# A change to a kernel

A Trainium2 kernel in raw Bass. Each change is traced through the code before it is run; then its result is given, and at the end why.

## The inputs

From the reference program:

~~~python
D_MODEL = 1024
BATCH = 1
SEQ = 256
DEPTH = 2
DEC_BATCH = 1
DEC_SEQ = 256
PAST_LEN = 128
GLA_HEADS = 4
GLA_DK = 64
GLA_DV = 128
GLA_KW = GLA_HEADS * GLA_DK
GLA_WIDTH = GLA_HEADS * GLA_DV
GLA_GATE_RANK = 16
GLA_GATE_TEMP = 16.0
GLA_CHUNK = 64
HY_WIDTH = D_MODEL - GLA_WIDTH
HY_ORDER = 2
HY_DIRS = 2
HY_SHORT = 3
HY_BANDS = 8
HY_EMB = 1 + 2 * HY_BANDS
HY_FFN = 64
HY_N_FILT = HY_ORDER * HY_DIRS * HY_WIDTH
HY_FAST_DECAY = 0.3
HY_SLOW_DECAY = 1.5
HY_DECAY_TARGET = 1e-2
D_FF = -(-8 * D_MODEL // (3 * 256)) * 256
NORM_EPS = 1e-6
IN_SIZES = (GLA_KW, GLA_KW, GLA_WIDTH, GLA_WIDTH, 2 * GLA_GATE_RANK, (HY_ORDER + 1) * HY_WIDTH)
IN_WIDTH = sum(IN_SIZES)
kernel_name = "hybrid_gla_hyena_encoder"
_drawn_inputs = setup_inputs
def setup_inputs(seed: int = 0) -> dict:
    key = jax.random.key(seed)
    keys = jax.random.split(key, 26)
    def nrm(i, shape, scale):
        return scale * jax.random.normal(keys[i], shape, jnp.float32)
    L = DEPTH
    return {
        'x_prompt': nrm(0, (BATCH, SEQ, D_MODEL), 1.0),
        'x_sample': nrm(1, (DEC_BATCH, DEC_SEQ, D_MODEL), 1.0),
        'norm_mix': 1.0 + nrm(2, (L, D_MODEL), 0.02),
        'w_in': nrm(3, (L, D_MODEL, IN_WIDTH), D_MODEL ** -0.5),
        'gla_wg_f': nrm(4, (L, GLA_GATE_RANK, GLA_KW), GLA_GATE_RANK ** -0.5),
        'gla_bg_f': nrm(5, (L, GLA_KW), 0.1),
        'gla_wg_b': nrm(6, (L, GLA_GATE_RANK, GLA_KW), GLA_GATE_RANK ** -0.5),
        'gla_bg_b': nrm(7, (L, GLA_KW), 0.1),
        'gla_norm': 1.0 + nrm(8, (L, GLA_DV), 0.02),
        'hy_conv_w': nrm(9, (L, HY_SHORT, (HY_ORDER + 1) * HY_WIDTH), 0.5),
        'hy_conv_b': nrm(10, (L, (HY_ORDER + 1) * HY_WIDTH), 0.02),
        'hy_w1': nrm(11, (L, HY_EMB, HY_FFN), HY_EMB ** -0.5),
        'hy_b1': nrm(12, (L, HY_FFN), 0.1),
        'hy_freq1': 1.0 + nrm(13, (L, HY_FFN), 0.02),
        'hy_w2': nrm(14, (L, HY_FFN, HY_FFN), HY_FFN ** -0.5),
        'hy_b2': nrm(15, (L, HY_FFN), 0.1),
        'hy_freq2': 1.0 + nrm(16, (L, HY_FFN), 0.02),
        'hy_w3': nrm(17, (L, HY_FFN, HY_N_FILT), 0.01),
        'hy_skip': nrm(18, (L, HY_ORDER, HY_WIDTH), 0.1),
        'hy_norm': 1.0 + nrm(19, (L, HY_WIDTH), 0.02),
        'w_out': nrm(20, (L, D_MODEL, D_MODEL), D_MODEL ** -0.5),
        'norm_ffn': 1.0 + nrm(21, (L, D_MODEL), 0.02),
        'w_gate': nrm(22, (L, D_MODEL, D_FF), D_MODEL ** -0.5),
        'w_up': nrm(23, (L, D_MODEL, D_FF), D_MODEL ** -0.5),
        'w_down': nrm(24, (L, D_FF, D_MODEL), D_FF ** -0.5),
        'norm_final': 1.0 + nrm(25, (D_MODEL,), 0.02),
    }
def setup_inputs(seed=0):
    import zlib
    import numpy as np
    out = dict(_drawn_inputs(seed))
    spreads = {}
    factors = {'gla_bg_f': 3.488,
     'gla_bg_b': 3.5,
     'gla_norm': 5.228,
     'hy_freq1': 3.156,
     'hy_freq2': 2.682,
     'hy_norm': 2.991,
     'norm_ffn': 2.913,
     'norm_final': 2.812}
    for name, (base, spread) in spreads.items():
        noise = np.random.default_rng([zlib.crc32(name.encode()), seed]).standard_normal(out[name].shape)
        drawn = base * np.exp(spread * noise) if base else spread * noise
        out[name] = jnp.asarray(drawn.astype(out[name].dtype))
    for name, factor in factors.items():
        out[name] = (out[name] * factor).astype(out[name].dtype)
    return out
~~~

## The kernel

This version passes the check below. Parts that the changes do not touch are left out, as marked.

~~~python
import math
from contextlib import ExitStack
import numpy as np
import concourse.bass as bass
from concourse import mybir
F32 = mybir.dt.float32
F32R = mybir.dt.float32r
U8 = mybir.dt.uint8
ALU = mybir.AluOpType
ACT = mybir.ActivationFunctionType
P = 128
D_MODEL, SEQ, NSEQ, DEPTH = 1024, 256, 2, 2
TOK = SEQ * NSEQ
HEADS, DK, DV, RANK, TEMP = 4, 64, 128, 16, 16.0
HY, ORDERS = 512, 2
EMB, FFN_HY = 17, 64
D_FF = 2816
EPS = 1e-6
KT = D_MODEL // P
FT = D_FF // P
CT = HY // P
TT = TOK // P
HALF = D_MODEL // 2
U_GLR = 0
U_OUT = 25
U_FFN = U_OUT + KT
U_DOWN = U_FFN + 2 * FT
UNITS = U_DOWN + FT
RING, RAW = 3, 2
KINDS = (("glr", 0), ("q", 0), ("q", 1), ("k", 0), ("k", 1), ("v", 0), ("hv", 0), ("hv", 1), ("hv", 2), ("hv", 3),
         ("v", 1), ("x1", 0), ("x1", 1), ("x1", 2), ("x1", 3), ("v", 2), ("v", 3),
         ("x2", 0), ("x2", 1), ("x2", 2), ("x2", 3), ("r", 0), ("r", 1), ("r", 2), ("r", 3))
BRANCH = {"hv": 0, "x1": CT, "x2": 2 * CT}
EVACS = [sum(k in ("q", "k", "v", "r") for k, _ in KINDS[:t + 1]) for t in range(U_OUT)]
CONVS = [sum(k in BRANCH for k, _ in KINDS[:t + 1]) for t in range(U_OUT)]
GROUP = 3
OUT_BANKS = ((2, 3), (4, 5), (0, 1), (6, 7))
DOWN_BANKS = ((6, 7), (0, 1), (2, 3), (4, 5))
START_BANKS = ((2, 3), (4, 5), (2, 3), (4, 5))
FREE_BANKS = (0, 1, 6, 7)
LEVELS = (128, 64, 32, 16, 8, 4, 2, 1)
MASKED = (16, 8, 4, 2, 1)
STEPS = ((0,), (1, 2, 3), (4, 5), (6, 7))
STEP_OF = (0, 1, 1, 1, 2, 2, 3, 3)
FACT = 6
LA, LC = 2, 4
V_AT = {(6, 0): 0, (11, 1): 1, (16, 0): 2, (17, 0): 3}
T_AT = {(10, 0): 0, (12, 0): 1, (16, 1): 2, (19, 1): 3}
D_AT = {(10, 1): 0, (11, 0): 1, (15, 0): 2, (15, 1): 3, (18, 1): 4, (19, 0): 5, (21, 0): 6, (21, 1): 7}
B_AT = {(13, 0): 0, (14, 1): 1, (17, 1): 2, (18, 0): 3, (20, 0): 4, (20, 1): 5, (22, 1): 6, (23, 0): 7}
C_CW = 0
C_CB = C_CW + 3 * 12
C_GN = C_CB + 12
C_BG = C_GN + 1
C_HN = C_BG + HEADS
# ... lines 56 to 59 left out
C_Z = C_F2 + 1
C_MISC = C_Z + HEADS * P
# ... lines 62 to 64 left out
N_PAR = C_W3 + ORDERS * HY
SKIP_ROW = 64
K_ID = 0
K_FEAT = K_ID + P + P // 2
K_DFT = K_FEAT + SEQ
K_INV = K_DFT + 4 * 2 * P
K_WIN = K_INV + 4 * SEQ
N_CST = K_WIN + 2 * HY
COMPS = 4
F_NET1, F_NET2, F_W3A, F_W3B = 5, 8, 11, 14
class Signal:
    def __init__(self, sem, per_layer):
        self.sem, self.per_layer = sem, per_layer
    def at(self, L, n):
        return L * self.per_layer + n
class Steps:
    def __init__(self, sem):
        self.sem, self.n = sem, 0
    def next(self):
        self.n += 1
        return self.n
def build(nc, x_d, units_d, par_d, cst_d, mask_d, gain_d, y_d):
    with ExitStack() as ctx:
        base = (nc.sbuf_base + 63) // 64 * 64
        place = [base]
        def sb(name, cols, dt=F32, at=None):
            size = cols * (1 if dt == U8 else 4)
            off = at
            if at is None:
                off = place[0]
                place[0] += (size + 31) // 32 * 32
            return nc.alloc_sbuf_tensor_at(name, [P, cols], dt, offset=off)
        def sem(name):
            return ctx.enter_context(nc.semaphore(name))
# ... lines 99 to 106 left out
        par = sb("par", N_PAR)
# ... lines 108 to 116 left out
        prod = sb("prod", 2 * HY, at=xs_at + 8 * HY)[:, :].rearrange("p (r c) -> p r c", r=2)
        sq = sb("sq", 2 * D_MODEL, at=xs_at)[:, :].rearrange("p (s c t) -> p s c t", s=NSEQ, c=CT)
        sg = sb("sg", 2 * TOK, at=xs_at)[:, :].rearrange("p (r t) -> p r t", r=2)
        hid = sb("hid", 2 * TOK, at=xs_at + 8 * TOK)[:, :].rearrange("p (r t) -> p r t", r=2)
# ... lines 121 to 124 left out
        cum_at = place[0]
        cum = sb("cum", HEADS * TOK)[:, :].rearrange("p (h t) -> p h t", h=HEADS)
        bt = sb("bt", HEADS * TOK)[:, :].rearrange("p (h t) -> p h t", h=HEADS)
        ring_at = place[0]
        ring = sb("ring", FACT * TOK)[:, :].rearrange("p (r t) -> p r t", r=FACT)
        amat = sb("amat", 4 * SEQ)[:, :].rearrange("p (k s j i) -> p k s j i", k=2, s=NSEQ, j=2)
        vt_at = place[0]
        v_tok = sb("v_tok", HEADS * TOK)[:, :].rearrange("p (h t c) -> p h t c", h=HEADS, t=TT)
# ... lines 133 to 150 left out
        zlog = u[:, 0:HEADS]
        zneg = v_tok.rearrange("p h t c -> p h (t c)")
        silu_r = kf[:, 0]
        rstd = kf[:, 1, 0]
# ... lines 155 to 159 left out
        mask_f = sb("mask_f", 2 * len(MASKED) * P, at=vt_at)[:, :]
        u_seq = u.rearrange("p c (s t) -> p c s t", s=NSEQ)
        ident = cst[:, K_ID:K_ID + P]
        feat = cst[0:EMB, K_FEAT:K_FEAT + SEQ]
# ... lines 164 to 167 left out
        ps = ctx.enter_context(nc.psum_tensor("ps", [P, 8, TOK], F32))
        def norm_banks(b):
            return START_BANKS if b == 0 else OUT_BANKS if b % 2 else DOWN_BANKS
        s_x = [sem(f"s_x{tt}") for tt in range(TT)]
        s_id, s_win, s_dft, s_inv, s_mask = sem("s_id"), sem("s_win"), sem("s_dft"), sem("s_inv"), sem("s_mask")
# ... lines 173 to 207 left out
        kfc = Signal(sem("s_kfc"), 8)
        zp = Signal(sem("s_zp"), 4)
        zabs = Signal(sem("s_zabs"), 4)
        zln = Signal(sem("s_zln"), 4)
        zmin = Signal(sem("s_zmin"), 4)
        scan = Signal(sem("s_scan"), 4)
        btd = Signal(sem("s_btd"), 4)
        evac = Signal(sem("s_evac"), 12)
        mid = Signal(sem("s_mid"), 12)
# ... lines 217 to 241 left out
        def lvl(h, l):
            return h * len(LEVELS) + l
        def step_at(n):
            return divmod(n, len(STEPS)) if 0 <= n < HEADS * len(STEPS) else None
        def split(t, s):
            return t.rearrange("p (n e s) -> p n e s", e=2, s=s)
        def half(n):
            return slice(HALF * n, HALF * n + HALF)
        def tok(tt):
            return slice(P * tt, P * tt + P)
        block = ctx.enter_context(nc.Block())
        @block.sync
        def _(sp):
            def load_unit(g):
                if g >= RAW:
                    sp.wait_ge(s_lo, g - RAW + 1)
                sp.dma_start(w_raw[:, g % RAW], units_d[g]).then_inc(s_raw[g % RAW], 16)
# ... lines 259 to 287 left out
        def _(act):
            def hi_unit(g):
                if g >= DEPTH * UNITS:
                    return
                act.wait_ge(s_raw[g % RAW], (g // RAW + 1) * 16)
                if g >= RING:
                    act.wait_ge(s_unit, g - RING + 1)
                nc.scalar.activation(w_hi[:, g % RING], w_raw[:, g % RAW], ACT.Copy).then_inc(s_hi, 1)
            def x_square(b, tt):
                for n in range(2):
                    if b == 0:
                        act.wait_ge(s_x[tt], 16)
                        junk = g12[:, D_MODEL * tt + HALF * n:D_MODEL * tt + HALF * n + HALF]
                    else:
                        act.wait_ge(xres.sem, xres.at(b - 1, 2 * tt + n + 1))
                        junk = ps[:, norm_banks(b)[tt][n], :]
                    nc.scalar.activation(junk, x[:, tt, half(n)], ACT.Square,
                                         accum_out=ss[:, 2 * tt + n:2 * tt + n + 1]).then_inc(xsq.sem, 1)
            def x_root(b, tt):
                act.wait_ge(xpre.sem, xpre.at(b, tt + 1))
                act.wait_ge(xsq.sem, xsq.at(b, 2 * tt + 2))
                nc.scalar.activation(rs[:, tt:tt + 1], ss[:, 2 * tt + 1:2 * tt + 2], ACT.Sqrt,
                                     bias=rs[:, TT + tt:TT + tt + 1], scale=1.0 / D_MODEL).then_inc(xrt.sem, 1)
            def x_round(b, tt):
                for n in range(2):
                    act.wait_ge(xt.sem, xt.at(b, 2 * tt + n + 1))
                    nc.scalar.activation(h_hi[:, 4 * n:4 * n + 4, tok(tt)],
                                         ps[:, norm_banks(b)[tt][n], :].rearrange("p (k t) -> p k t", k=4),
                                         ACT.Copy).then_inc(xhi.sem, 1)
            def round_tile(L, n):
                act.wait_ge(normed.sem, normed.at(L, n + 1))
                dst, src = (mg_hi[:, n], silu_r[:, n]) if n < HEADS else (mh_hi[:, n - HEADS], u[:, 8 + n - HEADS])
                nc.scalar.activation(dst, src, ACT.Copy).then_inc(ahi.sem, 1)
            def sine_of(L, n, dst, rows):
                act.wait_ge(turned.sem, turned.at(L, n + 1))
                nc.scalar.activation(dst[0:rows, :], arg[0:rows, :], ACT.Sin).then_inc(sine.sem, 1)
            def filter_copy(L, a, b):
                for n in range(a, b):
                    act.wait_ge(kfp.sem, kfp.at(L, n + 1))
                    nc.scalar.activation(kf[:, n // COMPS, n % COMPS], ps[:, 6 + n % 2, :], ACT.Copy)\
                        .then_inc(kfc.sem, 1)
            def gate_logs(L):
                for h in range(HEADS):
                    act.wait_ge(zp.sem, zp.at(L, h + 1))
                    nc.scalar.activation(zlog[:, h], ps[:, 2 + h, :], ACT.Abs,
                                         bias=par[:, C_BG + h:C_BG + h + 1]).then_inc(zabs.sem, 1)
                for h in range(HEADS):
                    act.wait_ge(zabs.sem, zabs.at(L, h + 1))
                    a = acs.next()
                    nc.scalar.activation(zlog[:, h], zlog[:, h], ACT.Exp, scale=-1.0).then_inc(acs.sem, 1)
                return a
            def gate_logs_end(L, a):
                for h in range(HEADS):
                    act.wait_ge(acs.sem, a - (HEADS - 1 - h))
                    nc.scalar.activation(zlog[:, h], zlog[:, h], ACT.Ln, bias=1.0).then_inc(zln.sem, 1)
            def evacuate(L, t):
                b = ps[:, t % 2, :]
                act.wait_ge(s_unit, L * UNITS + t + 1)
                kind, i = KINDS[t]
                if kind == "glr":
                    nc.scalar.activation(glr_t[:, :], b, ACT.Copy).then_inc(glrt.sem, 1)
                elif kind in ("q", "k"):
                    scale, fwd, bwd = (DK ** -0.5, g2, g1) if kind == "q" else (1.0, g1, g2)
                    for n in range(2):
                        h = 2 * i + n
                        rows = slice(DK * n, DK * n + DK)
                        nc.scalar.activation(fwd[0:DK, h], b[rows], ACT.Copy, scale=scale)
                        last = nc.scalar.activation(bwd[DK:P, h], b[rows], ACT.Copy, scale=scale)
                    last.then_inc(evac.sem, 1)
                elif kind == "v":
                    nc.scalar.activation(u[:, 8 + i], b, ACT.Copy).then_inc(evac.sem, 1)
                elif kind == "r":
                    if i == 0:
                        act.wait_ge(prd.sem, prd.at(L, 4))
                    nc.scalar.activation(silu_r[:, i], b, ACT.Silu).then_inc(evac.sem, 1)
                else:
                    c = BRANCH[kind] + i
                    if kind == "x2":
                        act.wait_ge(vtp.sem, vtp.at(L, HEADS))
                    nc.scalar.activation(u[:, c], b, ACT.Identity, bias=par[:, C_CB + c:C_CB + c + 1],
                                         scale=par[:, C_CW + 12 + c:C_CW + 13 + c]).then_inc(mid.sem, 1)
            def factors(L, slot):
                hp = step_at(slot - 4)
                if hp:
                    for l in STEPS[hp[1]]:
                        n = lvl(hp[0], l)
                        act.wait_ge(expo.sem, expo.at(L, n + 1))
                        nc.scalar.activation(ring[:, n % FACT], ring[:, n % FACT], ACT.Exp,
                                             scale=1.0 / TEMP).then_inc(fact.sem, 1)
            def cross_level(L, h):
                act.wait_ge(pair.sem, pair.at(L, 4 * h + 1))
                if h:
                    act.wait_ge(op_.sem, op_.at(L, h))
                nc.scalar.activation(amat[:, 1, :, 0], ps[:, LC, 0:SEQ].rearrange("p (s i) -> p s i", s=NSEQ), ACT.Copy)
                nc.scalar.activation(amat[:, 1, :, 1], ps[:, LC + 1, 0:SEQ].rearrange("p (s i) -> p s i", s=NSEQ),
                                     ACT.Copy).then_inc(cross.sem, 1)
            def big_levels(L, h):
                act.wait_ge(pair.sem, pair.at(L, 4 * h + 2))
                a = acs.next()
                nc.scalar.activation(amat[:, 0].rearrange("p s j i -> p (s j i)"), ps[:, LA, :], ACT.Copy)\
                    .then_inc(acs.sem, 1)
                act.wait_ge(acs.sem, a)
                bw = ps[:, LA + 1, :].rearrange("p (s j i) -> p s j i", s=NSEQ, j=2)
                for rows, cols in ((slice(64, P), slice(0, 64)), (slice(32, 64), slice(0, 32)),
                                   (slice(96, P), slice(64, 96))):
                    last = nc.scalar.activation(amat[rows, 0, :, :, cols], bw[rows, :, :, cols], ACT.Copy)
                last.then_inc(big.sem, 1)
            def v_copy(L, h):
                act.wait_ge(vtp.sem, vtp.at(L, h + 1))
                if h == 0:
                    act.wait_ge(scan.sem, scan.at(L, HEADS))
                nc.scalar.activation(v_tok[:, h].rearrange("p t c -> p (t c)"), ps[:, 6 + h % 2, :],
                                     ACT.Copy).then_inc(vtc.sem, 1)
            def o_copy(L, h):
                act.wait_ge(op_.sem, op_.at(L, h + 1))
                nc.scalar.activation(v_tok[:, h].rearrange("p t c -> p (t c)"), ps[:, LA, :], ACT.Copy)\
                    .then_inc(oc.sem, 1)
                nc.scalar.activation(ps[:, LA, :], ps[:, LA, :], ACT.Square).then_inc(osq.sem, 1)
            def turn_copy(L, i):
                for t in range(2):
                    act.wait_ge(utp.sem, utp.at(L, 2 * i + t + 1))
                    nc.scalar.activation(u_tok[:, t], ps[:, 6 + t, :], ACT.Copy).then_inc(utc.sem, 1)
            def hyena_square(L, s):
                if s == 0:
                    act.wait_ge(gated.sem, gated.at(L, 6))
                    act.wait_ge(ufp.sem, ufp.at(L, 8))
                else:
                    act.wait_ge(gated.sem, gated.at(L, 8))
                    act.wait_ge(yfd.sem, yfd.at(L, 8))
                nc.scalar.activation(sq[:, s], u[:, 8:12, SEQ * s:SEQ * s + SEQ], ACT.Square).then_inc(sqd.sem, 1)
# ... lines 418 to 436 left out
            filter_copy(0, 7, 8)
            x_round(0, 3)
            hi_unit(1)
            for L in range(DEPTH):
                for slot in range(U_OUT):
                    factors(L, slot)
                    hi_unit(L * UNITS + slot + 2)
                    if (slot - 1, 1) in V_AT:
                        v_copy(L, V_AT[slot - 1, 1])
                    if (slot - 1, 1) in T_AT:
                        turn_copy(L, T_AT[slot - 1, 1])
                    for h in range(HEADS):
                        if slot == 4 * h + 5:
                            cross_level(L, h)
                        if slot == 4 * h + 6:
                            big_levels(L, h)
                        if slot == 4 * h + 9:
                            o_copy(L, h)
                    if slot == 21:
                        act.wait_ge(o_ms.sem, o_ms.at(L, 1))
                        nc.scalar.activation(oss[:, :], oss[:, :], ACT.Sqrt).then_inc(o_rms.sem, 1)
                    if slot == 22:
                        hyena_square(L, 0)
                    if slot == 24:
                        hyena_square(L, 1)
                        round_tile(L, 0)
                        round_tile(L, 1)
                    if (slot, 0) in V_AT:
                        v_copy(L, V_AT[slot, 0])
                    if (slot, 0) in T_AT:
                        turn_copy(L, T_AT[slot, 0])
                    if slot == 1:
                        a = gate_logs(L)
                    evacuate(L, slot)
                    if L and slot < 3:
                        filter_copy(L, (3, 5, 7)[slot], (5, 7, 8)[slot])
                    if slot == 1:
                        gate_logs_end(L, a)
                round_tile(L, 2)
                round_tile(L, 3)
                hi_unit(L * UNITS + U_OUT + 2)
                hi_unit(L * UNITS + U_OUT + 3)
                act.wait_ge(hy_inv.sem, hy_inv.at(L, 1))
                nc.scalar.activation(rstd, rstd, ACT.Sqrt).then_inc(hy_rms.sem, 1)
                round_tile(L, 4)
                round_tile(L, 5)
                hi_unit(L * UNITS + U_OUT + 4)
                round_tile(L, 6)
                round_tile(L, 7)
                for k in range(5, KT):
                    hi_unit(L * UNITS + U_OUT + k)
                b, nxt = 2 * L + 1, L * UNITS + U_FFN
                x_square(b, 0)
                x_root(b, 0)
                x_square(b, 1)
                x_root(b, 1)
                x_round(b, 0)
                x_square(b, 2)
                x_root(b, 2)
                x_round(b, 1)
                x_square(b, 3)
                x_root(b, 3)
                hi_unit(nxt)
                x_round(b, 2)
                x_round(b, 3)
                hi_unit(nxt + 1)
                for f in range(FT):
                    g = L * UNITS + U_FFN + 2 * f
                    hi_unit(g + 2)
                    act.wait_ge(s_unit, g + 1)
# ... lines 507 to 510 left out
                    act.wait_ge(hidn.sem, hidn.at(L, f + 1))
                    nc.scalar.activation(hid_hi[:, f], hid[:, f % 2], ACT.Copy).then_inc(hhi.sem, 1)
                    if L + 1 < DEPTH:
                        if f == F_NET1 + 1:
# ... lines 515 to 543 left out
        def _(pool):
            def lo_unit(g):
                if g >= DEPTH * UNITS:
                    return
                pool.wait_ge(s_hi, g + 1)
                nc.gpsimd.tensor_tensor(w_lo[:, g % RING], w_raw[:, g % RAW], w_hi[:, g % RING].bitcast(F32),
                                        ALU.subtract).then_inc(s_lo, 1)
            def rest_tile(L, n):
                pool.wait_ge(ahi.sem, ahi.at(L, n + 1))
                if n < HEADS:
                    lo, src, hi = mg_lo[:, n], silu_r[:, n], mg_hi[:, n]
                else:
                    lo, src, hi = mh_lo[:, n - HEADS], u[:, 8 + n - HEADS], mh_hi[:, n - HEADS]
                nc.gpsimd.tensor_tensor(lo, src, hi.bitcast(F32), ALU.subtract).then_inc(alo.sem, 1)
            def exponents(L, slot):
                hp = step_at(slot - 3)
                if not hp:
                    return
                h, p = hp
                if p == 0:
                    pool.wait_ge(btd.sem, btd.at(L, h + 1))
                for l in STEPS[p]:
                    s, n = LEVELS[l], lvl(h, l)
# ... lines 567 to 569 left out
                    elif l == 4:
                        pool.wait_ge(zp.sem, zp.at(L, HEADS))
                    d, b = split(ring[:, n % FACT], s), split(bt[:, h], s)
                    m = cum[:, h, s - 1:TOK:2 * s].unsqueeze(2).to_broadcast([P, TOK // (2 * s), s])
                    nc.gpsimd.tensor_tensor(d[:, :, 0], m, b[:, :, 0], ALU.subtract)
                    nc.gpsimd.tensor_tensor(d[:, :, 1], b[:, :, 1], m, ALU.subtract).then_inc(expo.sem, 1)
            def sums(L, n):
                pool.wait_ge(prd.sem, prd.at(L, n + 1))
                d = n % 2
                re, im = spec[:, 2 * d], spec[:, 2 * d + 1]
                nc.gpsimd.tensor_tensor(re, re, prod[:, 0], ALU.subtract)
                nc.gpsimd.tensor_tensor(im, im, prod[:, 1], ALU.add).then_inc(yfd.sem, 1)
            nc.gpsimd.memset(ones[:, :], 1.0).then_inc(s_ones, 1)
            lo_unit(0)
# ... lines 584 to 613 left out
        def _(v):
            def x_add(b, tt):
                for n in range(2):
                    if n == 0:
                        v.wait_ge(outp.sem, outp.at(b - 1, tt + 1))
                    nc.vector.tensor_tensor(x[:, tt, half(n)], x[:, tt, half(n)], ps[:, norm_banks(b)[tt][n], :],
                                            ALU.add).then_inc(xres.sem, 1)
            def x_mean(b, tt):
                v.wait_ge(xsq.sem, xsq.at(b, 2 * tt + 1))
                nc.vector.tensor_scalar(rs[:, TT + tt:TT + tt + 1], ss[:, 2 * tt:2 * tt + 1], 1.0 / D_MODEL, EPS,
                                        ALU.mult, ALU.add).then_inc(xpre.sem, 1)
            def x_scale(b, tt):
                v.wait_ge(xrt.sem, xrt.at(b, tt + 1))
# ... lines 627 to 639 left out
            def x_rest(b, tt, n):
                v.wait_ge(xhi.sem, xhi.at(b, 2 * tt + n + 1))
                nc.vector.tensor_tensor(h_lo[:, 4 * n:4 * n + 4, tok(tt)],
                                        ps[:, norm_banks(b)[tt][n], :].rearrange("p (k t) -> p k t", k=4),
                                        h_hi[:, 4 * n:4 * n + 4, tok(tt)].bitcast(F32),
                                        ALU.subtract).then_inc(xlo.sem, 1)
# ... lines 646 to 662 left out
            def reduce_turn(L, n, rows, bank, b, f):
# ... lines 664 to 667 left out
                    v.wait_ge(sine.sem, sine.at(L, n))
                a = dve.next()
                nc.vector.tensor_scalar(t, ps[0:rows, bank, 0:SEQ], par[0:rows, b:b + 1], par[0:rows, f:f + 1],
                                        ALU.add, ALU.mult).then_inc(dve.sem, 1)
                v.wait_ge(dve.sem, a)
                magic = 1.5 * 2.0 ** 23
                a = dve.next()
                nc.vector.tensor_scalar(k, t, 1.0 / (2 * math.pi), magic, ALU.mult, ALU.add).then_inc(dve.sem, 1)
                v.wait_ge(dve.sem, a)
                a = dve.next()
                nc.vector.tensor_scalar(k, k, -magic, None, ALU.add).then_inc(dve.sem, 1)
                v.wait_ge(dve.sem, a)
                for c in TURN_PARTS:
                    a = dve.next()
                    nc.vector.scalar_tensor_tensor(out=t, in0=k, scalar=-c, in1=t, op0=ALU.mult,
                                                   op1=ALU.add).then_inc(dve.sem, 1)
                    v.wait_ge(dve.sem, a)
                nc.vector.tensor_scalar(t, t, PI_BELOW, -PI_BELOW, ALU.min, ALU.max).then_inc(turned.sem, 1)
            def hidden_pair(L):
                v.wait_ge(sine.sem, sine.at(L, 2))
                nc.vector.tensor_copy(hid_b[L][0:FFN_HY, :], hid_a[L][0:FFN_HY, :])
                a = dve.next()
                nc.vector.tensor_scalar(hid_b[L][FFN_HY:P, :], hid_a[L][FFN_HY:P, :], -1.0, None, ALU.mult)\
                    .then_inc(dve.sem, 1)
                v.wait_ge(dve.sem, a)
                nc.vector.memset(hid_a[L][FFN_HY:P, 0:1], 0.0).then_inc(hidab.sem, 1)
            def window(L, o):
                for n in range(4):
                    t, k = divmod(n, 2)
                    v.wait_ge(abp.sem, abp.at(L, 4 * o + n + 1))
                    nc.vector.tensor_tensor(ab[o][:, t, k], ps[:, FREE_BANKS[n], :], win[:, t], ALU.mult)\
                        .then_inc(abw.sem, 1)
            def gate_sums(L, h):
                v.wait_ge(zabs.sem, zabs.at(L, h + 1))
                nc.vector.tensor_scalar(zneg[:, h], ps[:, 2 + h, :], par[:, C_BG + h:C_BG + h + 1], 0.0,
                                        ALU.add, ALU.min).then_inc(zmin.sem, 1)
                v.wait_ge(zln.sem, zln.at(L, h + 1))
                v.wait_ge(zmin.sem, zmin.at(L, h + 1))
                for s in range(NSEQ):
                    cols = slice(SEQ * s, SEQ * s + SEQ)
                    last = nc.vector.tensor_tensor_scan(cum[:, h, cols], zneg[:, h, cols], zlog[:, h, cols],
                                                        0.0, ALU.add, ALU.subtract)
                last.then_inc(scan.sem, 1)
                v.wait_ge(scan.sem, scan.at(L, h + 1))
                b, c = (t[:, h].rearrange("p (s t) -> p s t", s=NSEQ) for t in (bt, cum))
                nc.vector.tensor_copy(b[0:DK], c[0:DK])
                nc.vector.tensor_copy(b[DK:P, :, 1:SEQ], c[DK:P, :, 0:SEQ - 1]).then_inc(btd.sem, 1)
            def scaled(L, slot):
                hp = step_at(slot - 4)
                if not hp:
                    return
                h, p = hp
                if p == 0:
                    v.wait_ge(evac.sem, evac.at(L, EVACS[3 + h // 2]))
                for l in STEPS[p]:
                    s, n = LEVELS[l], lvl(h, l)
                    v.wait_ge(fact.sem, fact.at(L, n + 1))
                    f = split(ring[:, n % FACT], s)
                    nc.vector.tensor_tensor(f[:, :, 0], split(g1[:, h], s)[:, :, 0], f[:, :, 0], ALU.mult)
                    nc.vector.tensor_tensor(f[:, :, 1], split(g2[:, h], s)[:, :, 1], f[:, :, 1], ALU.mult)\
                        .then_inc(xld.sem, 1)
            def put_levels(L, slot):
                hp = step_at(slot - 5)
                if not hp or hp[1] == 0:
                    return
                h, p = hp
                v.wait_ge(pair.sem, pair.at(L, 4 * h + p + 1))
                if p == 1:
                    v.wait_ge(big.sem, big.at(L, h + 1))
                done = 10 * h + (0, 0, 2, 6)[p]
                for l in (3,) if p == 1 else STEPS[p]:
                    for way in range(2):
                        if done:
                            v.wait_ge(put.sem, put.at(L, done))
                        nc.vector.copy_predicated(
                            amat[:, 0].rearrange("p s j i -> p (s j) i"),
                            mask[:, l - 3, way].unsqueeze(1).to_broadcast([P, 4, P]),
                            ps[:, (LC if l % 2 else LA) + way, :].rearrange("p (n c) -> p n c", n=4))\
                            .then_inc(put.sem, 1)
                        done += 1
            def short_conv(L, t):
                kind, i = KINDS[t]
                if kind not in BRANCH:
                    return
                c = BRANCH[kind] + i
                b = ps[:, t % 2, :].rearrange("p (s t) -> p s t", s=NSEQ)
                v.wait_ge(mid.sem, mid.at(L, CONVS[t]))
                a = dve.next()
                nc.vector.scalar_tensor_tensor(out=u_seq[:, c, :, 1:SEQ], in0=b[:, :, 0:SEQ - 1],
                                               scalar=par[:, C_CW + c:C_CW + c + 1], in1=u_seq[:, c, :, 1:SEQ],
                                               op0=ALU.mult, op1=ALU.add).then_inc(dve.sem, 1)
                v.wait_ge(dve.sem, a)
                nc.vector.scalar_tensor_tensor(out=u_seq[:, c, :, 0:SEQ - 1], in0=b[:, :, 1:SEQ],
                                               scalar=par[:, C_CW + 24 + c:C_CW + 25 + c],
                                               in1=u_seq[:, c, :, 0:SEQ - 1],
                                               op0=ALU.mult, op1=ALU.add).then_inc(conv.sem, 1)
            def products(L, n):
                o, d = n // 4, n % 2
                ur, ui = ps[:, 6, :], ps[:, 7, :]
                kr, ki = kf[:, o, 2 * d], kf[:, o, 2 * d + 1]
                v.wait_ge(ufp.sem, ufp.at(L, n + 1))
                if n:
                    v.wait_ge(yfd.sem, yfd.at(L, n))
                nc.vector.tensor_tensor(spec[:, 2 * d], ur, kr, ALU.mult)
                nc.vector.tensor_tensor(prod[:, 0], ui, ki, ALU.mult)
                nc.vector.tensor_tensor(prod[:, 1], ur, ki, ALU.mult)
                nc.vector.tensor_tensor(spec[:, 2 * d + 1], ui, kr, ALU.mult).then_inc(prd.sem, 1)
            def gating(L, n):
                o, s, b = n // 4, n // 2 % 2, n % 2
                v.wait_ge(conv.sem, conv.at(L, CONVS[KINDS.index((("x1", "x2")[o], 2 * b + 1))]))
                v.wait_ge(invp.sem, invp.at(L, n + 1))
                z = u[:, 4 * (o + 1) + 2 * b:4 * (o + 1) + 2 * b + 2, SEQ * s:SEQ * s + SEQ]
                nc.vector.tensor_tensor(z, ps[:, 6 + b, :].rearrange("p (c t) -> p c t", c=2), z, ALU.mult)\
                    .then_inc(gated.sem, 1)
            def o_sum(L, h):
                v.wait_ge(osq.sem, osq.at(L, h + 1))
                nc.vector.tensor_reduce(oss[:, TT * h:TT * h + TT], ps[:, LA, :].rearrange("p (t c) -> p t c", t=TT),
                                        mybir.AxisListType.X, ALU.add).then_inc(osum.sem, 1)
            def o_gate(L, h):
                v.wait_ge(otp.sem, otp.at(L, h + 1))
                v.wait_ge(evac.sem, evac.at(L, EVACS[U_OUT - HEADS + h]))
                nc.vector.scalar_tensor_tensor(out=silu_r[:, h], in0=ps[:, 2 + h, :], scalar=par[:, C_GN:C_GN + 1],
                                               in1=silu_r[:, h], op0=ALU.mult, op1=ALU.mult).then_inc(normed.sem, 1)
            v.wait_ge(s_id, 16)
            v.wait_ge(s_par, 16)
            reduce_turn(0, 0, FFN_HY, 0, C_B1, C_F1)
            reduce_turn(0, 1, P, 1, C_B2, C_F2)
            hidden_pair(0)
            v.wait_ge(s_win, 16)
            window(0, 0)
            window(0, 1)
            norm(0)
            v.wait_ge(s_mask, 16)
            nc.vector.tensor_copy(mask.rearrange("p l d c -> p (l d c)"), mask_f).then_inc(s_pre0, 1)
            v.wait_ge(s_pre0, 1)
            for L in range(DEPTH):
                for slot in range(U_OUT):
                    if (slot - 1, 1) in D_AT:
                        products(L, D_AT[slot - 1, 1])
                    if slot:
                        short_conv(L, slot - 1)
                    if (slot - 1, 1) in B_AT:
                        gating(L, B_AT[slot - 1, 1])
                    scaled(L, slot)
                    put_levels(L, slot)
                    if slot == 2:
                        nc.vector.memset(bt.rearrange("p h (s t) -> p (h s) t", s=NSEQ)[DK:P, :, 0:1], 0.0)
                        for h in range(HEADS):
                            gate_sums(L, h)
                    for h in range(HEADS):
                        if slot == 4 * h + 9:
                            o_sum(L, h)
                    if slot == 21:
                        v.wait_ge(osum.sem, osum.at(L, HEADS))
                        nc.vector.tensor_scalar(oss[:, :], oss[:, :], 1.0 / DV, EPS, ALU.mult, ALU.add)\
                            .then_inc(o_ms.sem, 1)
                    if slot == 22:
                        v.wait_ge(o_rms.sem, o_rms.at(L, 1))
                        a = dve.next()
                        nc.vector.reciprocal(oss[:, :], oss[:, :]).then_inc(dve.sem, 1)
                        v.wait_ge(dve.sem, a)
                        for h in range(HEADS):
                            nc.vector.tensor_tensor(
                                v_tok[:, h], v_tok[:, h],
                                oss[:, TT * h:TT * h + TT].unsqueeze(2).to_broadcast([P, TT, DV]),
                                ALU.mult).then_inc(osc.sem, 1)
                    if slot == 24:
                        o_gate(L, 0)
                        o_gate(L, 1)
                        o_gate(L, 2)
                    if (slot, 0) in D_AT:
                        products(L, D_AT[slot, 0])
                    if (slot, 0) in B_AT:
                        gating(L, B_AT[slot, 0])
                o_gate(L, 3)
                v.wait_ge(stat.sem, stat.at(L, 2))
                nc.vector.tensor_scalar(rstd, ps[:, 6, :], 1.0 / HY, EPS, ALU.mult, ALU.add).then_inc(hy_ms.sem, 1)
                v.wait_ge(hy_ms.sem, hy_ms.at(L, 1))
                nc.vector.reciprocal(rstd, rstd).then_inc(hy_inv.sem, 1)
# ... lines 847 to 873 left out
        def _(pe):
            def passes(bank, g, k, act_hi, act_lo, start, stop):
                out = ps[:, bank, :]
                hi, lo = w_hi[:, g % RING, P * k:P * k + P], w_lo[:, g % RING, P * k:P * k + P]
                nc.tensor.matmul(out, hi, act_hi, start=start, stop=False)
                nc.tensor.matmul(out, hi, act_lo, start=False, stop=False)
                return nc.tensor.matmul(out, lo, act_hi, start=False, stop=stop)
            def rows(banks, g, act_hi, act_lo, start, stop):
                for n in range(2):
                    nc.tensor.matmul(ps[:, banks[n], :], act_hi, w_hi[:, g % RING, half(n)], start=start, stop=False)
                    nc.tensor.matmul(ps[:, banks[n], :], act_hi, w_lo[:, g % RING, half(n)], start=False, stop=False)
                for n in range(2):
                    last = nc.tensor.matmul(ps[:, banks[n], :], act_lo, w_hi[:, g % RING, half(n)], start=False,
                                            stop=stop)
                return last
            def x_turn(b, tt, release=False):
                for k in range(KT):
                    if k % 4 == 0:
                        pe.wait_ge(xsd.sem, xsd.at(b, 2 * tt + k // 4 + 1))
                        if b == 0 and tt >= 2:
                            pe.wait_ge(xlo.sem, xlo.at(b, 2 * (tt - 2) + k // 4 + 1))
                    t = nc.tensor.transpose(ps[:, norm_banks(b)[tt][k // 4], P * (k % 4):P * (k % 4) + P],
                                            xs[:, tt % 2, P * k:P * k + P], ident)
                    if k % 4 == 3:
                        t.then_inc(xt.sem, 1)
                    elif k == 0 and release:
                        t.then_inc(s_unit, 1)
            def net_one(L):
                pe.wait_ge(s_par, 16 * (L + 1))
                nc.tensor.matmul(ps[0:FFN_HY, 0, 0:SEQ], par[0:EMB, C_W1:C_W1 + FFN_HY], feat, start=True,
                                 stop=True).then_inc(net.sem, 1)
            def net_two(L):
                pe.wait_ge(sine.sem, sine.at(L, 1))
                nc.tensor.matmul(ps[:, 1, 0:SEQ], par[0:FFN_HY, C_W2:C_W2 + P], hid1[0:FFN_HY, :],
                                 start=True, stop=True).then_inc(net.sem, 1)
# ... lines 909 to 915 left out
                    elif n == 0:
                        pe.wait_ge(hidab.sem, hidab.at(L, 1))
                    h = (hid_a[L], hid_b[L])[k][:, t * P:(t + 1) * P]
                    last = nc.tensor.matmul(ps[:, FREE_BANKS[n], :], h, w3, start=True, stop=n != 0)
                    if n == 0:
                        last = nc.tensor.matmul(ps[:, FREE_BANKS[0], :], skip_sel, skip, start=False, stop=True)
                    last.then_inc(abp.sem, 1)
            def filter_spectra(L, a, b):
                for n in range(a, b):
                    if n == 0:
                        pe.wait_ge(s_dft, 16)
                        pe.wait_ge(abw.sem, abw.at(L, 8))
                    if n < 2:
                        if L:
                            pe.wait_ge(xlo.sem, xlo.at(2 * L, n + 1))
                    else:
                        pe.wait_ge(kfc.sem, kfc.at(L, n - 1))
                    for t in range(2):
                        last = nc.tensor.matmul(ps[:, 6 + n % 2, :], dft[:, n % COMPS, t], ab[n // COMPS][:, t, n % 2],
                                                start=t == 0, stop=t == 1)
                    last.then_inc(kfp.sem, 1)
            def low_rank_gates(L):
                for h in range(HEADS):
                    if h == 0:
                        pe.wait_ge(glrt.sem, glrt.at(L, 1))
                    nc.tensor.matmul(ps[:, 2 + h, :], par[:, C_Z + P * h:C_Z + P * h + P], glr_t[:, :],
                                     start=True, stop=True).then_inc(zp.sem, 1)
            def level_step(L, h, p):
                pe.wait_ge(xld.sem, xld.at(L, lvl(h, STEPS[p][-1]) + 1))
                ways = [slice(DK * way, DK * way + DK) for way in range(2)]
                if p == 0:
                    if h == 0:
                        pe.wait_ge(scan.sem, scan.at(L, HEADS))
                    else:
                        pe.wait_ge(put.sem, put.at(L, 10 * h))
                    xl = ring[:, lvl(h, 0) % FACT]
                    for q in range(NSEQ):
                        low, up = slice(SEQ * q, SEQ * q + P), slice(SEQ * q + P, SEQ * q + SEQ)
                        for way, rows in enumerate(ways):
                            j, i = (low, up) if way == 0 else (up, low)
                            last = nc.tensor.matmul(ps[:, LC + way, P * q:P * q + P], xl[rows, j], xl[rows, i],
                                                    start=True, stop=True)
                    last.then_inc(pair.sem, 1)
                    return
                if p == 1:
                    if h:
                        pe.wait_ge(osum.sem, osum.at(L, h))
                    for n in range(TT):
                        nc.tensor.matmul(ps[:, LA, P * n:P * n + P], g1[:, h, tok(n)], g2[:, h, tok(n)],
                                         start=True, stop=True)
                    for l in (1, 2):
                        s, xl = LEVELS[l], ring[:, lvl(h, l) % FACT]
                        for q in range(NSEQ):
                            for n in range(SEQ // (2 * s)):
                                low, up = 2 * s * n, 2 * s * n + s
                                for way, rows in enumerate(ways):
                                    j, i = (low, up) if way == 0 else (up, low)
                                    col = SEQ * q + P * (j // P) + i % P
                                    nc.tensor.matmul(ps[j % P:j % P + s, LA + way, col:col + s],
                                                     xl[rows, SEQ * q + j:SEQ * q + j + s],
                                                     xl[rows, SEQ * q + i:SEQ * q + i + s], start=True, stop=True)
                    pe.wait_ge(cross.sem, cross.at(L, h + 1))
                else:
                    pe.wait_ge(put.sem, put.at(L, 10 * h + (0, 0, 2, 6)[p]))
                    pe.wait_ge(big.sem, big.at(L, h + 1))
# ... lines 981 to 987 left out
            def turn_v(L, h):
                t = KINDS.index(("v", h))
                pe.wait_ge(evac.sem, evac.at(L, EVACS[t]))
                if h == 0:
                    pe.wait_ge(kfc.sem, kfc.at(L, 8))
                if h in (1, 2):
                    pe.wait_ge(prd.sem, prd.at(L, 2 * h))
                if h == 3:
                    pe.wait_ge(utc.sem, utc.at(L, 6))
                for n in range(TT):
                    last = nc.tensor.transpose(ps[:, 6 + h % 2, P * n:P * n + P], u[:, 8 + h, tok(n)], ident)
                last.then_inc(vtp.sem, 1)
            def attend(L, h):
                pe.wait_ge(put.sem, put.at(L, 10 * h + 10))
                pe.wait_ge(cross.sem, cross.at(L, h + 1))
                pe.wait_ge(vtc.sem, vtc.at(L, h + 1))
                for s in range(NSEQ):
                    for i in range(2):
                        for j in range(2):
                            last = nc.tensor.matmul(ps[:, LA, P * (2 * s + i):P * (2 * s + i) + P],
                                                    amat[:, int(i != j), s, j], v_tok[:, h, 2 * s + j],
                                                    start=j == 0, stop=j == 1)
                last.then_inc(op_.sem, 1)
            def turn_o(L, h):
                pe.wait_ge(osc.sem, osc.at(L, h + 1))
                for n in range(TT):
                    last = nc.tensor.transpose(ps[:, 2 + h, P * n:P * n + P], v_tok[:, h, n], ident)
                last.then_inc(otp.sem, 1)
# ... lines 1016 to 1056 left out
            def sum_square(L, s):
                pe.wait_ge(sqd.sem, sqd.at(L, s + 1))
                pe.wait_ge(gated.sem, gated.at(L, 7))
                for c in range(CT):
                    last = nc.tensor.matmul(ps[:, 6, SEQ * s:SEQ * s + SEQ], ones[:, :], sq[:, s, c],
                                            start=c == 0, stop=c == CT - 1)
                last.then_inc(stat.sem, 1)
# ... lines 1064 to 1220 left out
TURN_PARTS = (6.28125, 0.0019350051879882812, 3.019916050561733e-07)
PI_BELOW = 3.1415925
def constants():
    t = np.arange(SEQ)
    n = 2 * SEQ
    def angle(f):
        return np.pi * ((t[:, None] * (2 * f[None, :] + 1)) % (2 * n)) / n
    f = np.arange(P)
    dft = np.stack([np.cos(angle(f)), -np.sin(angle(f)), np.cos(angle(f + P)), -np.sin(angle(f + P))])
# ... lines 1230 to 1244 left out
    for l, s in enumerate(MASKED):
        same = j // (2 * s) == i // (2 * s)
        masks[:, l, 0] = same & (j // s % 2 == 0) & (i // s % 2 == 1)
        masks[:, l, 1] = same & (j // s % 2 == 1) & (i // s % 2 == 0)
    return cst, masks.reshape(P, -1)
def columns(v):
    return v.reshape(-1, P).T
def pack_units(a, L):
    def tiles(w):
        return w.reshape(KT, P, -1, P).transpose(2, 1, 0, 3).reshape(-1, P, KT * P)
    w_in = a["w_in"][L]
    first = {"q": 0, "k": 256, "v": 512, "r": 1024, "hv": 1568, "x1": 2080, "x2": 2592}
    cols = [np.tile(w_in[:, 1536:1568], (1, 4)) if kind == "glr" else w_in[:, first[kind] + P * i:first[kind] + P * i + P]
            for kind, i in KINDS]
    gate, up = tiles(a["w_gate"][L]), tiles(a["w_up"][L])
    return np.concatenate([
        tiles(np.concatenate(cols, axis=1)), a["w_out"][L].reshape(KT, P, D_MODEL),
        np.stack([gate, up], axis=1).reshape(-1, P, KT * P), a["w_down"][L].reshape(FT, P, D_MODEL),
    ])
def pack_par(a, L):
    par = np.zeros((P, N_PAR), np.float32)
# ... lines 1266 to 1269 left out
    for h in range(HEADS):
        k = slice(DK * h, DK * h + DK)
        par[0:DK, C_BG + h] = a["gla_bg_f"][L][k]
        par[DK:P, C_BG + h] = a["gla_bg_b"][L][k]
        par[0:RANK, C_Z + P * h:C_Z + P * h + DK] = a["gla_wg_f"][L][:, k]
        par[RANK:2 * RANK, C_Z + P * h + DK:C_Z + P * h + P] = a["gla_wg_b"][L][:, k]
    par[:, C_HN:C_B1] = columns(a["hy_norm"][L])
    par[0:FFN_HY, C_B1] = a["hy_b1"][L]
# ... lines 1278 to 1280 left out
        par[rows, C_B2] = a["hy_b2"][L]
        par[rows, C_F2] = a["hy_freq2"][L]
# ... lines 1283 to 1285 left out
    par[SKIP_ROW, C_MISC:C_W3] = a["hy_skip"][L].reshape(-1)
    return par
def kernel(**inputs):
    import concourse.bacc as bacc
# ... lines 1290 to 1303 left out
    args = [nc.dram_tensor(n, v.shape, mybir.dt.from_np(v.dtype), kind="ExternalInput").ap()
            for n, v in arrays.items()]
    y = nc.dram_tensor("out_y", (TT, P, D_MODEL), F32, kind="ExternalOutput").ap()
    build(nc, *args, y)
    r = run_bass_kernel_spmd(nc, [arrays], core_ids=[0])
    y = r.results[0]["out_y"].reshape(NSEQ, 1, SEQ, D_MODEL)
    return np.ascontiguousarray(y[0]), np.ascontiguousarray(y[1])
~~~

## The check

Each version is built for the chip and then run in the instruction-level simulator with its race detector on. The run must end, and the outputs must be finite and agree with the reference within bounds. A version can fail by a data race, a semaphore race, a deadlock, NaN or inf, wrong values, a read of memory that it has not written, or a refusal by the build. The simulator fills memory that was never written with NaN and refuses most reads of bytes that still belong to an earlier tile.

## Change 1, to the kernel above

~~~diff
--- before.py
+++ after.py
@@ -335,11 +335,14 @@
                     act.wait_ge(zabs.sem, zabs.at(L, h + 1))
                     a = acs.next()
                     nc.scalar.activation(zlog[:, h], zlog[:, h], ACT.Exp, scale=-1.0).then_inc(acs.sem, 1)
-                return a
-            def gate_logs_end(L, a):
                 for h in range(HEADS):
                     act.wait_ge(acs.sem, a - (HEADS - 1 - h))
                     nc.scalar.activation(zlog[:, h], zlog[:, h], ACT.Ln, bias=1.0).then_inc(zln.sem, 1)
+            def shift_sums(L, h):
+                act.wait_ge(scan.sem, scan.at(L, h + 1))
+                b, c = (t[:, h].rearrange("p (s t) -> p s t", s=NSEQ) for t in (bt, cum))
+                nc.scalar.activation(b[0:DK], c[0:DK], ACT.Copy)
+                nc.scalar.activation(b[DK:P, :, 1:SEQ], c[DK:P, :, 0:SEQ - 1], ACT.Copy).then_inc(btd.sem, 1)
             def evacuate(L, t):
                 b = ps[:, t % 2, :]
                 act.wait_ge(s_unit, L * UNITS + t + 1)
@@ -466,12 +469,14 @@
                     if (slot, 0) in T_AT:
                         turn_copy(L, T_AT[slot, 0])
                     if slot == 1:
-                        a = gate_logs(L)
+                        gate_logs(L)
+                    if slot in (2, 3):
+                        shift_sums(L, 2 * (slot - 2))
                     evacuate(L, slot)
+                    if slot in (2, 3):
+                        shift_sums(L, 2 * (slot - 2) + 1)
                     if L and slot < 3:
                         filter_copy(L, (3, 5, 7)[slot], (5, 7, 8)[slot])
-                    if slot == 1:
-                        gate_logs_end(L, a)
                 round_tile(L, 2)
                 round_tile(L, 3)
                 hi_unit(L * UNITS + U_OUT + 2)
@@ -697,10 +702,13 @@
                     v.wait_ge(abp.sem, abp.at(L, 4 * o + n + 1))
                     nc.vector.tensor_tensor(ab[o][:, t, k], ps[:, FREE_BANKS[n], :], win[:, t], ALU.mult)\
                         .then_inc(abw.sem, 1)
+            def gate_parts(L):
+                for h in range(HEADS):
+                    v.wait_ge(zabs.sem, zabs.at(L, h + 1))
+                    nc.vector.tensor_scalar(zneg[:, h], ps[:, 2 + h, :], par[:, C_BG + h:C_BG + h + 1], 0.0,
+                                            ALU.add, ALU.min).then_inc(zmin.sem, 1)
+                nc.vector.memset(bt.rearrange("p h (s t) -> p (h s) t", s=NSEQ)[DK:P, :, 0:1], 0.0)
             def gate_sums(L, h):
-                v.wait_ge(zabs.sem, zabs.at(L, h + 1))
-                nc.vector.tensor_scalar(zneg[:, h], ps[:, 2 + h, :], par[:, C_BG + h:C_BG + h + 1], 0.0,
-                                        ALU.add, ALU.min).then_inc(zmin.sem, 1)
                 v.wait_ge(zln.sem, zln.at(L, h + 1))
                 v.wait_ge(zmin.sem, zmin.at(L, h + 1))
                 for s in range(NSEQ):
@@ -708,10 +716,6 @@
                     last = nc.vector.tensor_tensor_scan(cum[:, h, cols], zneg[:, h, cols], zlog[:, h, cols],
                                                         0.0, ALU.add, ALU.subtract)
                 last.then_inc(scan.sem, 1)
-                v.wait_ge(scan.sem, scan.at(L, h + 1))
-                b, c = (t[:, h].rearrange("p (s t) -> p s t", s=NSEQ) for t in (bt, cum))
-                nc.vector.tensor_copy(b[0:DK], c[0:DK])
-                nc.vector.tensor_copy(b[DK:P, :, 1:SEQ], c[DK:P, :, 0:SEQ - 1]).then_inc(btd.sem, 1)
             def scaled(L, slot):
                 hp = step_at(slot - 4)
                 if not hp:
@@ -810,8 +814,9 @@
                         gating(L, B_AT[slot - 1, 1])
                     scaled(L, slot)
                     put_levels(L, slot)
+                    if slot == 1:
+                        gate_parts(L)
                     if slot == 2:
-                        nc.vector.memset(bt.rearrange("p h (s t) -> p (h s) t", s=NSEQ)[DK:P, :, 0:1], 0.0)
                         for h in range(HEADS):
                             gate_sums(L, h)
                     for h in range(HEADS):
@@ -945,7 +950,7 @@
                 ways = [slice(DK * way, DK * way + DK) for way in range(2)]
                 if p == 0:
                     if h == 0:
-                        pe.wait_ge(scan.sem, scan.at(L, HEADS))
+                        pe.wait_ge(zmin.sem, zmin.at(L, HEADS))
                     else:
                         pe.wait_ge(put.sem, put.at(L, 10 * h))
                     xl = ring[:, lvl(h, 0) % FACT]
~~~

### Trace

1. The diff, hunk by hunk.
   - `gate_logs` absorbs the Ln loop (`zlog`, `acs`, `zln`). New ACT `shift_sums` waits `scan`, reads `cum`, writes `bt`, increments `btd`.
   - ACT slots: Ln moves ahead of `evacuate(L, 1)`. Slots 2 and 3 call `shift_sums` for heads 0, 1 and 2, 3, around the evacuation.
   - DVE `gate_parts` takes the four `zneg` writes from banks 2 to 5 (`zmin`) and the `bt` memset.
   - `gate_sums` loses those writes, its wait on `scan` and both copies into `bt`.
   - DVE slot 1 calls `gate_parts`; the memset leaves slot 2.
   - PE `level_step`, h=0, p=0: the wait becomes `zmin.at(L, HEADS)` in place of `scan.at(L, HEADS)`.

2. Ln counts. Four `acs.next()` calls give, say, 1 to 4 and leave `a`=4. The Ln waits are `a - (HEADS - 1 - h)`: 1, 2, 3, 4, each the Exp of the same head. In layer 1 the base shifts equally. `a` is local and read in the same function, so dropping its return leaves no stale name: the caller is now `gate_logs(L)`.

3. Operands of `shift_sums`. `b` and `c` are `[128, 2, 256]` float32 SBUF views. The forward copy covers partitions 0..63. The backward copy covers 64..127, with columns 1..255 from 0..254, giving `[64, 2, 255]` on both sides. Input and output start on the same partition. ScalarE reads and writes SBUF, so both operands are legal. Only the second copy carries `btd`; the ScalarE queue is strict FIFO as the Trainium skill states in its SBUF/PSUM and engine notes, and `btd` sits on the later of the two. The signal therefore covers both.

4. Are the column-0 bytes of `bt[DK:P]` ready before Pool reads them? The memset covers `[64, 8, 1]`, element 0 of each head and sequence; the shift covers 1..255, so the pieces are disjoint and complete. Pool waits `btd.at(L, h + 1)`. That increment follows ACT's wait on `scan.at(L, h + 1)`. The scans stand after the memset on DVE, also a strict FIFO. The chain is memset, scan, `scan`, ACT copy, `btd`, Pool. It holds for h=0 (`btd` 1) and h=3 (`btd` 4), and in layer 1 for 5 and 8.

5. Does ACT read a completed `cum`? Head 0 waits for `scan` 1, incremented by the second sequence's scan. The first sequence's scan precedes it on the same queue. Heads 1, 2, 3 wait for 2, 3, 4. The removed DVE self-wait on `scan` guarded only the copies that went with it; the next head's scan touches other `cum` columns.

6. `gate_parts` for h=0: `zabs` 1 means that the Abs read of bank 2 has completed, so DVE reads bank 2 while ACT may be at bank 3. For h=3, `zabs` 4 precedes the read of bank 5. PE wrote each bank before `zp`, before `zabs`. No bank is used by two engines at once here. `gate_sums` still waits `zln` and `zmin` of its head before each scan.

7. What did `scan.at(L, HEADS)` protect on PE? PE's first level product writes banks `LC` and `LC + 1`, 4 and 5. Their earlier readers are Abs on ACT and the `tensor_scalar` on DVE. `zmin` 4 comes after all four DVE reads, and each of those followed its `zabs`. Banks 2 and 3, written later at p=1, are covered too. The matmul operand `ring` is covered by `xld`. Neither `cum`, `zneg` nor `zlog` is written by PE, so the weaker wait keeps every bank ordering.

8. Other users of the scan inputs. `v_tok` is first overwritten by `v_copy(L, 0)`, which waits `scan.at(L, HEADS)` itself. `zlog` is `u[:, 0:4]`; its first overwrite is the `hv` evacuation at slot 6 on ACT, and ACT has by then waited `scan` 4 in slot 3. Both reads close on those lines.

9. Does an earlier write hit aliased bytes in layer 1? Layer 1 still runs filter copies 5, 6 in slot 1 and 7 in slot 2. The old Ln followed copies 5 and 6; now it precedes them, so `cum` can be written before spectra 5 and 6 end. The placement of `ab` is left out. Test: if `ab[1]` lay under all of `cum`, the old scans, gated by copies only through 6, could already overwrite the input of spectrum 7, with nothing printed ordering them. That makes full overlap inconsistent with the passing version. `bt` is similar: the old memset stood before any gate wait at slot 2, and the new one is later. A partial overlap cannot be excluded from the printed lines.

10. `zneg[:, 1:4]` is also earlier: it used to follow the previous head's scan. Could it overwrite `glr_t` while PE still reads it for later heads? The placement of `glr_t` is left out. The Pool line `elif l == 4: pool.wait_ge(zp.sem, zp.at(L, HEADS))` guards a write to ring slot 4 against the low-rank products, which points to `glr_t` lying there and not in `v_tok`. In layer 0 `mask_f` shares `v_tok`, but its copy completes under `s_pre0` before the loop.

11. Cycle check. ACT slot 1 needs `zp` and its own `acs`. DVE slot 1 needs `zabs` 1 to 4, all from ACT slot 1. DVE slot 2 needs `zln`, from ACT slot 1, ahead of the evacuation. ACT slot 2 needs `scan` 1 and 2, and slot 3 needs `scan` 3 and 4, all produced by DVE slot 2 without any later ACT action. `short_conv` for slots 0 and 1 returns at once, because those kinds are `glr` and `q`. Pool's first exponent needs `btd` 1 from ACT slot 2; ACT first needs `expo` 1 in slot 4. Before its slot-2 shift, ACT runs `hi_unit(4)`, needing `s_unit` 2 and raw unit 4, whose load needs `s_lo` 3. The Pool slot loop is left out; that needs only the third lo unit before its first exponent.

12. Reuse across layers. Layer 1's scan overwrites `cum` read by ACT and Pool in layer 0. ACT's read leads to `btd`, Pool, `expo`, ACT Exp, `fact`, and DVE's wait in `scaled`. The DVE memset of `bt` is ordered by the same chain. `btd` has four increments per layer, all now from ACT, matching `Signal(..., 4)`; DVE no longer increments it.

13. Weighing. No printed dependency is lost and no cycle was found. The riskiest new access is ACT's write of `bt` beside DVE's memset and Pool's read; `act.wait_ge(scan.sem, scan.at(L, h + 1))` with `btd` closes it. What remains is an alias of `cum` or `zneg` in left-out lines, which would be a race in layer 1. The forecast is that the version passes.

Verdict before the run: it passes the check (chance of passing: 88 in 100).

### Result

The version passed the check. It also gave the right result on a Trainium2 chip.

## Why change 1 passed

A near version failed with a data race:

~~~text
PsumBankConflict: PSUM bank conflict (core 0): Activation READ(ps) and the earlier DVE READ(ps) both use PSUM bank 2, partitions 0-31, and nothing orders them: the earlier instruction is DVE instruction #51 and engine Activation is only synchronized with DVE instructions through #49.
[cut]
~~~

From that version to this one:

~~~diff
--- before.py
+++ after.py
@@ -705,5 +705,5 @@
             def gate_parts(L):
                 for h in range(HEADS):
-                    v.wait_ge(zp.sem, zp.at(L, h + 1))
+                    v.wait_ge(zabs.sem, zabs.at(L, h + 1))
                     nc.vector.tensor_scalar(zneg[:, h], ps[:, 2 + h, :], par[:, C_BG + h:C_BG + h + 1], 0.0,
                                             ALU.add, ALU.min).then_inc(zmin.sem, 1)
@@ -951,5 +951,4 @@
                 if p == 0:
                     if h == 0:
-                        pe.wait_ge(zabs.sem, zabs.at(L, HEADS))
                         pe.wait_ge(zmin.sem, zmin.at(L, HEADS))
                     else:
~~~

The sharpest spot is bank 2 to 5, which two engines read: ScalarE through `nc.scalar.activation(zlog[:, h], ps[:, 2 + h, :], ACT.Abs` and VectorE through the `tensor_scalar` into `zneg[:, h]`. Moved to slot 1, `gate_parts` runs beside `gate_logs`. The line that keeps them apart is `v.wait_ge(zabs.sem, zabs.at(L, h + 1))`: VectorE touches bank 2 + h only after that head's Abs has completed.

The near version had `v.wait_ge(zp.sem, zp.at(L, h + 1))` there. Both readers were then released by the same matmul, with no order between them. The message reports that: Activation READ and DVE READ on bank 2, partitions 0-31. It names no instruction text, but head 0's Abs and `tensor_scalar` are the likely pair. The rule, from the message and from the Trainium skill's PSUM page, is that two engines may not use one bank and quadrant at once, reads against reads included.

With reads in the order Abs, then `tensor_scalar`, `zmin` 4 implies all four Abs reads as well. So the PE wait on `zmin` is enough to protect banks 4 and 5, and the near version's extra PE wait on `zabs` is not needed. The shifted copies are held by `act.wait_ge(scan.sem, scan.at(L, h + 1))` before and `btd` after.

The trace in hindsight. The forecast was right. Steps 6 and 7 decided it: step 6 puts each VectorE read after its `zabs`, and step 7 draws from this that `zmin` 4 covers both readers of the banks. The recounts agree: `btd` 1 and 4, then 5 and 8 in layer 1; `hi_unit(4)` needs `s_unit` 2 and its load `s_lo` 3; the `hv` evacuation is slot 6. Step 9 rests on the left-out placement of `ab`, step 10 on that of `glr_t` with a guess from `elif l == 4:`, and step 11 on the left-out Pool loop. The clean run leaves no race or deadlock there that the checker sees. Step 13 ranked the `bt` write as riskiest; the near version's failure lay at the banks of step 6 instead.

To carry over. When a PSUM read is moved to run beside another engine's read of the same bank, check that one read waits for the other's completion and not merely for the matmul that feeds both. Before dropping a PE wait on one reader, check that the remaining semaphore implies that reader too.
